# A change to a kernel

A Trainium2 kernel in raw Bass. Each change is traced through the code before it is run; then its result is given, and at the end why.

## The inputs

From the reference program:

~~~python
D_MODEL = 1024
BATCH = 1
SEQ = 512
DEPTH = 1
DEC_BATCH = 1
DEC_SEQ = 256
PAST_LEN = 128
MLA_HEADS = 8
MLA_NOPE_DIM = 64
MLA_ROPE_DIM = 32
MLA_V_DIM = 64
Q_LORA_RANK = 256
KV_LORA_RANK = 128
ROPE_THETA = 10000.0
DIFF_HEADS = 4
DIFF_HEAD_DIM = 64
MLA_WIDTH = MLA_HEADS * MLA_V_DIM
DIFF_WIDTH = DIFF_HEADS * 2 * DIFF_HEAD_DIM
MIX_WIDTH = MLA_WIDTH + DIFF_WIDTH
IN_SIZES = (Q_LORA_RANK, KV_LORA_RANK, MLA_ROPE_DIM, DIFF_WIDTH, DIFF_WIDTH, DIFF_WIDTH)
IN_WIDTH = Q_LORA_RANK + KV_LORA_RANK + MLA_ROPE_DIM + 3 * DIFF_WIDTH
N_EXPERTS = 16
N_GROUPS = 4
EXPERTS_PER_GROUP = N_EXPERTS // N_GROUPS
TOP_K = 2
D_FF_EXPERT = 512
Q_BLOCK = 128
LN_EPS = 1e-5
RMS_EPS = 1e-6
ALPHA = (2 * DEPTH) ** 0.25
BETA = (8 * DEPTH) ** -0.25
kernel_name = "hybrid_mla_diffattn_grouped_moe_encoder"
_drawn_inputs = setup_inputs
def setup_inputs(seed: int = 0) -> dict:
    key = jax.random.key(seed)
    ks = jax.random.split(key, 26)
    def nrm(k, shape, scale):
        return jax.random.normal(k, shape, jnp.float32) * scale
    return {
        'x_prompt': nrm(ks[0], (BATCH, SEQ, D_MODEL), 1.0),
        'x_sample': nrm(ks[1], (DEC_BATCH, DEC_SEQ, D_MODEL), 1.0),
        'ln0_g': 1.0 + nrm(ks[2], (D_MODEL,), 0.01),
        'ln0_b': nrm(ks[3], (D_MODEL,), 0.01),
        'w_in': nrm(ks[4], (DEPTH, D_MODEL, IN_WIDTH), D_MODEL ** -0.5),
        'g_q': 1.0 + nrm(ks[5], (DEPTH, Q_LORA_RANK), 0.01),
        'g_kv': 1.0 + nrm(ks[6], (DEPTH, KV_LORA_RANK), 0.01),
        'w_uq': nrm(ks[7], (DEPTH, Q_LORA_RANK, MLA_HEADS * (MLA_NOPE_DIM + MLA_ROPE_DIM)), Q_LORA_RANK ** -0.5),
        'w_ukv': nrm(ks[8], (DEPTH, KV_LORA_RANK, MLA_HEADS * (MLA_NOPE_DIM + MLA_V_DIM)), KV_LORA_RANK ** -0.5),
        'lam_q1': nrm(ks[9], (DEPTH, DIFF_HEAD_DIM), 0.1),
        'lam_k1': nrm(ks[10], (DEPTH, DIFF_HEAD_DIM), 0.1),
        'lam_q2': nrm(ks[11], (DEPTH, DIFF_HEAD_DIM), 0.1),
        'lam_k2': nrm(ks[12], (DEPTH, DIFF_HEAD_DIM), 0.1),
        'g_sub': 1.0 + nrm(ks[13], (DEPTH, 2 * DIFF_HEAD_DIM), 0.01),
        'w_o': nrm(ks[14], (DEPTH, MIX_WIDTH, D_MODEL), BETA * MIX_WIDTH ** -0.5),
        'ln1_g': 1.0 + nrm(ks[15], (DEPTH, D_MODEL), 0.01),
        'ln1_b': nrm(ks[16], (DEPTH, D_MODEL), 0.01),
        'w_router': nrm(ks[17], (D_MODEL, N_EXPERTS), D_MODEL ** -0.5),
        'b_router': nrm(ks[18], (N_EXPERTS,), 0.01),
        'w_gate': nrm(ks[19], (DEPTH, N_EXPERTS, D_MODEL, D_FF_EXPERT), D_MODEL ** -0.5),
        'w_up': nrm(ks[20], (DEPTH, N_EXPERTS, D_MODEL, D_FF_EXPERT), D_MODEL ** -0.5),
        'w_down': nrm(ks[21], (DEPTH, N_EXPERTS, D_FF_EXPERT, D_MODEL), BETA * D_FF_EXPERT ** -0.5),
        'ln2_g': 1.0 + nrm(ks[22], (DEPTH, D_MODEL), 0.01),
        'ln2_b': nrm(ks[23], (DEPTH, D_MODEL), 0.01),
    }
def setup_inputs(seed=0):
    import zlib
    import numpy as np
    out = dict(_drawn_inputs(seed))
    spreads = {}
    factors = {'g_q': 8.0,
     'g_kv': 8.0,
     'lam_q1': 3.614,
     'lam_k1': 8.0,
     'g_sub': 19.67,
     'ln1_b': 2.783,
     'ln2_g': 31.836,
     'ln2_b': 32.84,
     'lam_q2': 3.068,
     'lam_k2': 4.484}
    for name, (base, spread) in spreads.items():
        noise = np.random.default_rng([zlib.crc32(name.encode()), seed]).standard_normal(out[name].shape)
        drawn = base * np.exp(spread * noise) if base else spread * noise
        out[name] = __import__('jax').numpy.asarray(drawn.astype(out[name].dtype))
    for name, factor in factors.items():
        out[name] = (out[name] * factor).astype(out[name].dtype)
    return out
~~~

## The kernel

This version passes the check below. Parts that the changes do not touch are left out, as marked.

~~~python
import math
import concourse.bass as bass
from concourse import mybir
F = mybir.dt.float32
FR = mybir.dt.float32r
I32 = mybir.dt.int32
ALU = mybir.AluOpType
ACT = mybir.ActivationFunctionType
AX = mybir.AxisListType.X
P = 128
D = 1024
KD = D // P
# ... lines 13 to 27 left out
FF = 512
# ... lines 29 to 38 left out
def encoder_trunk(nc, x_prompt, x_sample, ln0_g, ln0_b, w_in, g_q, g_kv, w_uq, w_ukv, lam_q1, lam_k1,
                  lam_q2, lam_k2, g_sub, w_o, ln1_g, ln1_b, w_router, b_router, w_gate, w_up, w_down,
# ... lines 41 to 43 left out
    def at(name, kb, shape, dt=F):
        n = 1
        for s in shape[1:]:
            n *= s
        assert base + kb * KB + (2 if dt == mybir.dt.bfloat16 else 4) * n <= nc.sbuf_usable_end, name
        return nc.alloc_sbuf_tensor_at(name, list(shape), dt, offset=base + int(kb * KB))
# ... lines 50 to 63 left out
    ident = small("ident", [P, P])
# ... lines 65 to 71 left out
    psum = [nc.alloc_psum_tensor(f"bank{i}", [P, 512], F) for i in range(8)]
# ... lines 73 to 122 left out
    dqk = [[at(f"{n}{i}", ((78, 81, 84, 87), (96, 99, 114, 117))[i][j], [P, TOK], FR)
            for j, n in enumerate(("dq_h", "dq_l", "dk_h", "dk_l"))] for i in range(2)]
    dvv = [[at(f"{n}{i}", ((90, 93), (120, 123))[i][j], [P, NT, P], FR) for j, n in enumerate(("dv_h", "dv_l"))] for i in range(2)]
# ... lines 126 to 200 left out
    def wait(eng, semaphore, value):
        if not isinstance(value, int) or value > 0:
            eng.wait_ge(semaphore, value)
            if eng is nc.gpsimd and not isinstance(value, int):
                eng.sem_inc(s_passed, 1)
# ... lines 206 to 238 left out
        if h == 3:
            bank_order[4] += [("V", 1, tp) for tp in range(3)]
        if h in BLOCK_OF:
            bank_order[4].append(("B", BLOCK_OF[h], 0))
        if h + 2 < HEADS:
            bank_order[5] += [("K", h + 2, 0), ("K", h + 2, 1), ("Q", h + 2, 0), ("Q", h + 2, 1)]
        if h in BLOCK_OF:
            bank_order[5].append(("B", BLOCK_OF[h], 1))
    bank_of = {g: b for b in FILL_BANKS for g in bank_order[b]}
    nth = {g: i for b in FILL_BANKS for i, g in enumerate(bank_order[b])}
    nth_high = {g: i for b in FILL_BANKS for i, g in enumerate([g for g in bank_order[b] if g[0] != "Q"])}
    nth_q = {("Q", h, x): 2 * h + x for h in range(HEADS) for x in range(2)}
    def wait_filled(eng, g):
        eng.wait_ge(s_f[bank_of[g]], nth[g] + 1)
    def wait_high(eng, g):
        eng.wait_ge(s_fh[bank_of[g]], nth_high[g] + 1)
    def wait_released(eng, g):
        eng.wait_ge(s_fr[bank_of[g]], nth[g] + 1)
    def filled(g):
        bank = psum[bank_of[g]]
        if g[0] == "v":
            return bank[:], dv_st[g[1] % 2][0][:], dv_st[g[1] % 2][1][:]
        if g[0] == "V":
            vs = slice(2 * g[2], 2 * g[2] + 2)
            return bank[:].rearrange("p (t n) -> p t n", t=2), v_h[g[1]][:, vs, :], v_l[g[1]][:, vs, :]
        t0, n, _ = SEQS[g[2]]
        if g[0] == "B":
            return bank[:, 0:n], st_h[:, t0:t0 + n], st_l[:, t0:t0 + n]
        i = g[1] % 2
        r = slice(NOPE * i, NOPE * i + NOPE)
        return bank[r, 0:n], k_h[i][r, t0:t0 + n], k_l[i][r, t0:t0 + n]
    MT = HEADS * NT
    DT = DH * NT
    Z0 = MT + 1
    def mtile(g):
        h, i = g // NT, g % NT
        x = int(i >= NT_P)
        return h, x, SEQS[x][1], SEQS[x][2], i - NT_P * x
    def dtile(g):
        h, i = g // NT, g % NT
        x = int(i >= NT_P)
        return h, x, SEQS[x][1], SEQS[x][2], i - NT_P * x
    def unit_last(w):
        return (w // 2) * NT + (NT_P if w % 2 == 0 else NT) - 1
    def mla_free(h, x):
        return NT * (h - 2) + (NT_P if x == 0 else NT)
    B_PIECES = {2: (0, 0, 0, 7), 3: (0, 0, 7, 15), 5: (0, 0, 15, 17), 0: (-1, 0, 17, 24)}
    B_LATE = {0: (-1, 1, 0, 8), 1: (-1, 1, 8, 24)}
    KQ_SLOTS = {2: ("K", 0), 3: ("K", 1), 4: ("Q", 0), 5: ("Q", 1)}
    O_EARLY, O_LATE, O_ADDS_FIRST, O_ADDS_LAST = {}, {}, {}, {}
    for k in range(0, 4, 2):
        z = 3 + 3 * (k // 2)
        O_EARLY[z], O_LATE[z], O_ADDS_FIRST[z + 1] = ((k, 0, 6),), ((k, 6, 12),), k
        O_LATE[z + 1], O_EARLY[z + 2], O_ADDS_LAST[z + 2] = ((k + 1, 0, 6),), ((k + 1, 6, 12),), k + 1
    WO_SLOTS = {15: 0, 16: 1, 17: 2, 21: 3}
    for k in range(4, 12):
        z = 9 + 2 * (k - 4)
        O_EARLY[z], O_LATE[z], O_EARLY[z + 1], O_ADDS_LAST[z + 1] = ((k, 0, 4),), ((k, 4, 8),), ((k, 8, 12),), k
    W_BANKS = (7, 4)
    ln1g_sb = at("ln1g_sb", 30, [P, D])
# ... lines 299 to 305 stand in the diff
    wh_ = {X: [at(f"e{X}h{i}", kb + 4 * i, [P, 2 * FF], FR) for i in range(4)] for X, kb in (("U", 6), ("D", 38), ("G", 126))}
    wl_ = {X: [at(f"e{X}l{i}", kb + 4 * i, [P, 2 * FF], FR) for i in range(4)] for X, kb in (("U", 22), ("D", 54))}
    wl_["G"] = [at(f"eGl{i}", (142, 146, 182, 186)[i], [P, 2 * FF], FR) for i in range(4)]
    x1_rows = nc.dram_tensor("x1_rows", (TOK + P, D), F).ap()
    acc_rows = nc.dram_tensor("acc_rows", (TOK + P, D), F).ap()
    cursor = [150 * KB]
    def tmp(name, shape, dt=F):
        n = 4
        for v in shape[1:]:
            n *= v
        off = cursor[0]
        cursor[0] += (n + 31) // 32 * 32
        assert cursor[0] <= 162 * KB, name
        return nc.alloc_sbuf_tensor_at(name, list(shape), dt, offset=base + off)
    BF = mybir.dt.bfloat16
    wr_sb = tmp("wr_sb", [P, KD, NE])
    br_sb = tmp("br_sb", [P, NE])
    before = tmp("before", [P, P], BF)
    ones = tmp("ones", [P, P], BF)
    i128 = tmp("i128", [P, P], BF)
    i32a = tmp("i32a", [P, P], I32)
    itile = tmp("itile", [P, MAX_TILES])
    iexp = tmp("iexp", [P, NE])
    iexp_up = tmp("iexp_up", [P, NE])
    unit = tmp("unit", [P, NE])
    prow = tmp("prow", [P, 1])
    padrow = tmp("padrow", [P, 1])
    tile_base = tmp("tile_base", [P, 2, NT])
    sg = tmp("sg", [P, NT, NE])
    bs = tmp("bs", [P, NT, NE])
    beat = tmp("beat", [P, NT * NG, EPG, EPG])
    rank = tmp("rank", [P, NT, NE])
    top2 = tmp("top2", [P, NT, NE])
    gscore = tmp("gscore", [P, NT, NG])
    gbeat = tmp("gbeat", [P, NT, NG, NG])
    grank = tmp("grank", [P, NT * NG])
    gsel = tmp("gsel", [P, NT * NG])
    picks = tmp("picks", [P, 2, NT, NE])
    prod = tmp("prod", [P, 2, NT, NE])
    prod2 = tmp("prod2", [P, 2, NT, NE])
    member = tmp("member", [P, NT + 1, NE], BF)
    more = tmp("more", [P, NE])
    upto = tmp("upto", [P, NE])
    cnt_i = tmp("cnt_i", [P, NE], I32)
    first_more = tmp("first_more", [P, NE])
    r1 = tmp("r1", [P, NT])
    gate = tmp("gate", [P, 2, NT])
    place = tmp("place", [P, 2, NT])
    place_i = tmp("place_i", [P, 2, NT], I32)
    blk = tmp("blk", [P, 2, NT])
    low = tmp("low", [P, 2, NT])
    row_less_low = tmp("row_less_low", [P, 2, NT])
    exp_of = tmp("exp_of", [P, 2, NT])
    tile_of = tmp("tile_of", [P, 2, NT])
    idx_f = tmp("idx_f", [P, MAX_TILES])
    le = tmp("le", [1, MAX_MORE + 1, NE])
    te_f = tmp("te_f", [1, MAX_TILES])
    hot = at("hot", 162, [P, 2 * NT, P], BF)
    in_tile = at("in_tile", 165, [P, 2 * NT, MAX_TILES])
    vals = at("vals", 167, [P, 2 * NT, 2, MAX_TILES], BF)
    gate_part = at("gate_part", 172, [P, 3, 2 * NT], BF)
    gate_rest = at("gate_rest", 173, [P, 2, 2 * NT])
    gate_vals = at("gate_vals", 174, [P, 2 * NT, 3, MAX_TILES], BF)
    idx_tab = small("idx_tab", [P, MAX_TILES], I32)
    gate_tab = small("gate_tab", [P, MAX_TILES])
    tile_expert = small("tile_expert", [1, MAX_TILES], I32)
    n_more_sb = small("n_more_sb", [1, 1], I32)
    s_ln1w, s_rt = sem("ln1_weights_landed"), sem("router_weights_landed")
    s_x1 = sem("x1_ready")
    s_x1t, s_x1e, s_log = sem("x1_transposed"), sem("x1T_ready"), sem("logits")
    s_ax, s_x1st, s_stored = sem("scaled_x1"), sem("x1_stored"), [sem(f"scaled_x1_stored{i}") for i in range(2)]
    s_zrow, s_zst = sem("zero_rows"), sem("zero_rows_stored")
    s_consts = sem("router_constants")
    s_rexp, s_member, s_prefix = sem("router_exp"), sem("router_members"), sem("router_prefix")
    s_hot, s_vals, s_slots = sem("one_hots"), sem("one_hot_values"), sem("slot_table")
    s_gvals, s_gslots = sem("one_hot_gates"), sem("slot_gates")
# ... lines 382 to 392 stand in the diff
    idx_g = small("idx_g", [P, 1], I32)
    s_idxtab, s_idxg, s_gather = sem("index_table_ready"), sem("gather_index"), sem("rows_gathered")
    def gather_rows():
        nc.gpsimd.indirect_dma_start(out=xg[:], out_offset=None, in_=x1_rows,
                                     in_offset=bass.IndirectOffsetOnAxis(ap=idx_g[:, 0:1], axis=0),
                                     bounds_check=TOK + P - 1, oob_is_err=False).then_inc(s_gather, 16)
    def diff_banks(g):
        return ((0, 1), (7, 4))[g % 2]
    turned_probs = psum[5]
    def out_bank(g):
        return psum[(6, 2)[g % 2]][:, 0:P]
    def mix_parts(n, c):
        return ((mixM_h, mixM_l), (mixD_h, mixD_l))[n][0][:, c, :], ((mixM_h, mixM_l), (mixD_h, mixD_l))[n][1][:, c, :]
    def front_sync(sp):
        def load_x(t):
            src = x_prompt[0, t * P:(t + 1) * P, :] if t < NT_P else x_sample[0, (t - NT_P) * P:(t - NT_P + 1) * P, :]
            sp.dma_start(res[:, t, :], src).then_inc(s_x[t], 16)
        def load_block(b):
            if b >= 2:
                wait_filled(sp, ("B", b - 2, 1))
            sp.dma_start(wb_raw[b % 2][:].rearrange("p (c n) -> p c n", c=KD), w_in_v[:, :, block_cols(b)]).then_inc(s_wb[b % 2], 16)
        def load_q_weights(p):
            if p >= 2:
                wait_filled(sp, ("Q", 2 * p - 3, 1))
            else:
                sp.wait_ge(s_c, NT)
            sp.dma_start(mq_raw[p % 2][:], w_uq_v[:, :, 2 * p:2 * p + 2, :]).then_inc(s_mq[p % 2], 16)
        def store_x(t):
            sp.wait_ge(s_xln, t + 1)
            sp.dma_start(xln_rows[t * P:(t + 1) * P, :], res[:, t, :]).then_inc(s_xst, 16)
        def store_v(t):
            wait_released(sp, ("v", t))
            for j in range(2):
                sp.dma_start(dv_rows[j][t * P:(t + 1) * P, :], f32(dv_st[t % 2][j][:])).then_inc(s_vst[t % 2], 16)
        def store_block(b):
            wait_released(sp, ("B", b, 0))
            wait_released(sp, ("B", b, 1))
            for j, t in enumerate((st_h, st_l)):
                sp.dma_start(dqk_rows[j][b], f32(t[:])).then_inc(s_bst, 16)
        def load_diff(h):
            for j in range(4):
                sp.dma_start(f32(dqk[h % 2][j][:]), dqk_rows[j % 2][2 * h + j // 2]).then_inc(s_dop[h % 2], 16)
            for j in range(2):
                sp.dma_start(f32(dvv[h % 2][j][:]), dv_rows[j][:, h * P:(h + 1) * P].rearrange("(t p) n -> p t n", p=P)
                             ).then_inc(s_dop[h % 2], 16)
        def load_wo(n):
            for c in range(4):
                sp.dma_start(wo_raw[n][c][:], w_o[0, (4 * n + c) * P:(4 * n + c + 1) * P, :]).then_inc(s_wo[n], 16)
        load_x(0)
        sp.dma_start(ln_g[:], bcast(ln0_g, D)).then_inc(s_lng, 16)
        sp.dma_start(ln_b[:], bcast(ln0_b, D)).then_inc(s_lnb, 16)
        for i in range(2):
            cs = slice(4 * i, 4 * i + 4)
            sp.dma_start(wc_raw[:, cs, :], w_in_v[:, cs, 0:CW]).then_inc(s_wc[i], 16)
            if i == 0:
                load_x(1)
        for i in range(2):
            cs = slice(4 * i, 4 * i + 4)
            sp.dma_start(wv_raw[:, cs, :], w_in_v[:, cs, CW + 2 * DW:CW + 3 * DW]).then_inc(s_wv[i], 16)
            load_x(2 + i)
# ... lines 453 to 460 left out
        for i, v in enumerate((lam_q1, lam_k1, lam_q2, lam_k2)):
# ... lines 462 to 514 left out
    def front_pe(pe):
        def transpose_x(t):
            pe.wait_ge(s_xln, t + 1)
            for hf in range(2):
                q = 2 * t + hf
                wait(pe, s_tl, q - 1)
                for j in range(4):
                    c = 4 * hf + j
                    last = nc.tensor.transpose(psum[q % 2][:, j * P:(j + 1) * P], res[:, t, c * P:(c + 1) * P], ident[:])
# ... lines 524 to 529 left out
        def highs_first(pairs):
            return [p for i, p in enumerate(pairs) if i % 3 < 2] + pairs[2::3]
# ... lines 532 to 576 left out
        def turn_c(p):
# ... lines 578 to 584 left out
            for i in range(nt):
                t = t0 // P + i
                src = craw[:, t, j * P:(j + 1) * P] if j < 3 else krd[:, t, :, :].rearrange("p a n -> p (a n)")
                last = nc.tensor.transpose(psum[6 + p % 2][:, i * P:(i + 1) * P], src, ident[:])
# ... lines 589 to 639 left out
        def turn_probs(g):
# ... lines 641 to 644 left out
            for j in range(mtile(g)[3]):
                js = slice(j * P, (j + 1) * P)
                t = nc.tensor.transpose(psum[2 + g % 2][:, js], me[g % NME][:, js], ident[:])
            t.then_inc(m_pt, 1)
        def product(w, js):
# ... lines 650 to 657 left out
            pairs = three([(v_h[h // 4][:, t, vs], v_l[h // 4][:, t, vs], pT_h[x][:, j, :], pT_l[x][:, j, :])
                           for j, t in enumerate(range(SEQS[x][0] // P, SEQS[x][0] // P + nk))])
# ... lines 660 to 703 left out
        def diff_turn_probs(g):
# ... lines 705 to 708 left out
            for j in range(dtile(g)[3]):
                js = slice(j * P, (j + 1) * P)
                t = nc.tensor.transpose(turned_probs[:, js], pp[g % 2][:, js], ident[:])
# ... lines 712 to 723 left out
        def diff_turn_output(g):
            pe.wait_ge(s_osb, g + 1)
            nc.tensor.transpose(out_bank(g), o_sb[g % 2][:], ident[:]).then_inc(s_ot, 1)
# ... lines 727 to 1053 left out
    def front_pool(pool):
# ... lines 1055 to 1065 left out
        def low(out, raw, hi):
            return nc.gpsimd.tensor_tensor(out, raw, f32(hi), ALU.subtract)
# ... lines 1068 to 1112 left out
        nc.gpsimd.memset(ident[:], 0.0).then_inc(s_ident, 1)
        nc.gpsimd.memset(minus_half[:], -0.5).then_inc(s_ident, 1)
        pool.wait_ge(s_ident, 2)
        nc.gpsimd.affine_select(out=ident[:], in_=ident[:], compare_op=ALU.not_equal, fill=1.0, base=0,
# ... lines 1117 to 1153 left out
    def front_dve(dve):
# ... lines 1155 to 1178 left out
        def c_variance(t):
            dve.wait_ge(s_cq, 2 * t + 2)
            for i, n in enumerate((QR, KVR)):
# ... lines 1182 to 1368 left out
                ln_shift(t + 1)
            c_variance(t - 1)
            if t != 4:
                low(("v", (0, 1, None, 2)[t - 2]))
            if t == 2:
                dve.wait_ge(s_const, CONSTS)
                lv = lam_in[:].rearrange("p (a b) n -> p a b n", b=2)
                then(nc.vector.tensor_tensor(lam_prod[:], lv[:, :, 0, :], lv[:, :, 1, :], ALU.mult))
                nc.vector.reduce_sum(lam_s[:], lam_prod[:], axis=AX).then_inc(s_lam, 1)
            if t == 4:
                dve.wait_ge(s_lam, 2)
                then(nc.vector.tensor_tensor(lam_col[:], lam_e[:, 0:1], lam_e[:, 1:2], ALU.subtract))
                nc.vector.tensor_scalar_add(lam_col[:], lam_col[:], LAM_INIT).then_inc(s_lam, 1)
                dve.wait_ge(s_const, CONSTS)
                nc.vector.tensor_scalar_mul(gsub_col[:], gsub_col[:], 1.0 - LAM_INIT)
            if t == NT - 1:
                rotate(0)
        c_normed(4)
        c_variance(5)
        c_normed(5)
        rotate(1)
        low(("v", 3))
        c_low(0)
        c_low(1)
        c_low(2)
        c_low(3)
        low(("v", 4))
        low(("v", 5))
        for p in range(4, 8):
            c_low(p)
        low(("B", 0, 0))
        low(("B", 0, 1))
        low(("K", 0, 0))
        low(("K", 0, 1))
        q_rotated(0, 0)
        q_rotated(0, 1)
        low(("V", 0, 0))
        low(("V", 0, 1))
        low(("K", 1, 0))
        maximum(0)
        low(("K", 1, 1))
        low(("V", 0, 2))
        q_rotated(1, 0)
        maximum(1)
        reciprocal(0)
        low(("B", 1, 0))
        maximum(2)
        reciprocal(1)
        q_rotated(1, 1)
        for s in range(MT + 3):
            if s == 1:
                low(("B", 1, 1))
            mla_slot(s)
            if s >= Z0 - 4:
                diff_slot(s - Z0)
        for z in range(MT + 3 - Z0, DT + 4):
            diff_slot(z)
    with nc.Block() as block:
        @block.sync
        def _(sp):
# ... lines 1429 to 1435 stand in the diff
            sp.wait_ge(s_pv, DT)
# ... lines 1437 to 1451 stand in the diff
                sp.dma_start(acc_rows[t * P:(t + 1) * P, :], ax[t % 2][:]).then_inc(s_stored[t % 2], 16)
            sp.wait_ge(s_zst, 32)
            for i in range(2):
                sp.wait_ge(s_stored[i], 16 * (NT // 2))
# ... lines 1456 to 1467 stand in the diff
            def turn_x1(t):
                pe.wait_ge(s_x1, t + 1)
                pe.wait_ge(s_bias, 2 * DT)
                wait(pe, s_x1e, 2 * t)
                for hf in range(2):
                    for j in range(4):
                        c = 4 * hf + j
                        last = nc.tensor.transpose(psum[hf][:, j * P:(j + 1) * P], res[:, t, c * P:(c + 1) * P], ident[:])
                    last.then_inc(s_x1t, 1)
            def logits(t):
                pe.wait_ge(s_x1e, 2 * t + 2)
                pe.wait_ge(s_rt, 32)
                pe.wait_ge(s_y, 12)
                for c in range(KD):
                    last = nc.tensor.matmul(psum[2][:, t * NE:(t + 1) * NE], x1T[:, c, :], wr_sb[:, c, :],
                                            start=(c == 0), stop=(c == KD - 1))
                last.then_inc(s_log, 1)
            for k in range(16, 18):
                front_o_part(k, 0, 12)
            turn_x1(0)
            for t in range(3, NT):
                front_o_part(12 + 2 * t, 0, 12)
                front_o_part(13 + 2 * t, 0, 12)
                logits(t - 3)
                turn_x1(t - 2)
            logits(NT - 3)
            turn_x1(NT - 2)
            logits(NT - 2)
            turn_x1(NT - 1)
            logits(NT - 1)
            pe.wait_ge(s_member, 1)
            pe.wait_ge(s_consts, 1)
            pe.wait_ge(s_y, 24)
            m = member[:].rearrange("p t e -> p (t e)")
            nc.tensor.matmul(psum[3][:, 0:(NT + 1) * NE], before[:], m, start=True, stop=False)
            for d in range(1, NT + 1):
                last = nc.tensor.matmul(psum[3][:, d * NE:(NT + 1) * NE], ones[:], m[:, 0:(NT + 1 - d) * NE], start=False,
                                        stop=(d == NT))
            last.then_inc(s_prefix, 1)
            pe.wait_ge(s_vals, 1)
            for n in range(2 * NT):
                pe.wait_ge(s_hot, n + 1)
                last = nc.tensor.matmul(psum[5][:, 0:2 * MAX_TILES], hot[:, n, :], vals[:, n].rearrange("p a b -> p (a b)"),
                                        start=(n == 0), stop=(n == 2 * NT - 1))
            last.then_inc(s_slots, 1)
            pe.wait_ge(s_gvals, 1)
            for n in range(2 * NT):
                last = nc.tensor.matmul(psum[7][:, 0:3 * MAX_TILES], hot[:, n, :],
                                        gate_vals[:, n].rearrange("p a b -> p (a b)"), start=(n == 0), stop=(n == 2 * NT - 1))
            last.then_inc(s_gslots, 1)
        @block.scalar
        def _(act):
# ... lines 1520 to 1526 stand in the diff
                if t == NT - 1:
                    act.wait_ge(s_o, 24)
                    high0("G", range(3))
                act.wait_ge(s_x1, t + 1)
                if t >= 2:
                    act.wait_ge(s_stored[t % 2], 16 * (t // 2))
                for hf in range(2):
                    act.wait_ge(s_x1t, 2 * t + hf + 1)
                    wait(act, s_log, t)
                    nc.scalar.activation(x1T[:, 4 * hf:4 * hf + 4, :], psum[hf][:].rearrange("p (c n) -> p c n", c=4),
                                         ACT.Copy).then_inc(s_x1e, 1)
                if t == NT - 1:
                    high0("G", range(3, 4))
                nc.scalar.activation(ax[t % 2][:], res[:, t, :], ACT.Copy, scale=ALPHA).then_inc(s_ax, 1)
            act.wait_ge(s_log, NT)
            nc.scalar.activation(sg[:], psum[2][:, 0:NT * NE].rearrange("p (t e) -> p t e", t=NT), ACT.Exp,
                                 scale=-1.0).then_inc(s_rexp, 1)
            act.wait_ge(s_x1st, 16 * NT)
            act.wait_ge(s_ax, NT)
            act.wait_ge(s_x1t, 2 * NT)
            high0("U", range(4))
            act.wait_ge(s_stored[0], 16 * (NT // 2))
            high0("D", range(4))
        @block.gpsimd
        def _(pool):
            n = [0]
            def done(ins):
                n[0] += 1
                ins.then_inc(s_pool2, 1)
                pool.wait_ge(s_pool2, n[0])
            s_pool2 = sem("router_pool_step")
            front_pool(pool)
            pool.wait_ge(s_pv, DT)
            nc.gpsimd.memset(ax[1][:], 0.0).then_inc(s_zrow, 1)
            done(nc.gpsimd.memset(before[:], 1.0))
            nc.gpsimd.memset(ones[:], 1.0)
            nc.gpsimd.memset(unit[:], 1.0)
            nc.gpsimd.memset(beat[:], 0.0)
            nc.gpsimd.memset(gbeat[:], 0.0)
            nc.gpsimd.memset(member[:], 0.0)
            done(nc.gpsimd.affine_select(out=before[:], in_=before[:], compare_op=ALU.is_gt, fill=0.0, base=0,
                                         pattern=[[1, P]], channel_multiplier=-1))
            def counted(dst, pattern, base0, mult):
                w = 1
                for _, k in pattern:
                    w *= k
                done(nc.gpsimd.iota(i32a[:, 0:w], pattern=pattern, base=base0, channel_multiplier=mult))
                done(nc.gpsimd.tensor_copy(dst, i32a[:, 0:w]))
            counted(i128[:], [[1, P]], 0, 0)
            counted(itile[:], [[1, MAX_TILES]], 0, 0)
            counted(iexp[:], [[1, NE]], 0, 0)
            counted(iexp_up[:], [[1, NE]], 1 - NE, 0)
            counted(prow[:], [[1, 1]], 0, 1)
            counted(padrow[:], [[1, 1]], TOK, 1)
            counted(tile_base[:].rearrange("p a t -> p (a t)"), [[0, 2], [P, NT]], -TOK, 0)
            nc.gpsimd.memset(te_f[:], 0.0).then_inc(s_consts, 1)
            for t in range(NT):
                pool.wait_ge(s_var, NT + t + 1)
                nc.gpsimd.tensor_tensor(rstd[:, t:t + 1], mv[:, t, 1:2], minus_half[:, 0:1], ALU.pow).then_inc(s_rstd, 1)
# ... lines 1586 to 1592 left out
        def _(dve):
# ... lines 1594 to 1612 left out
            for i in range(4):
                dve.wait_ge(s_hi["G"], i + 1)
                nc.vector.tensor_tensor(wl_["G"][i][:], raw["G"][i][:], f32(wh_["G"][i][:]), ALU.subtract).then_inc(s_lo["G"], 1)
# ... lines 1616 to 1713 left out
            then(tt(prod[:].rearrange("p a t e -> p a (t e)"), picks[:].rearrange("p a t e -> p a (t e)"), scores, ALU.mult))
            dve.wait_ge(s_slots, 1)
            then(ts(idx_f[:], psum[5][:, 0:MAX_TILES], padrow[:], None, ALU.add))
            tt(idx_tab[:], idx_f[:], psum[5][:, MAX_TILES:2 * MAX_TILES], ALU.add).then_inc(s_idxtab, 1)
            a = step(tt(le[:], upto[0:1, :].unsqueeze(1).to_broadcast([1, MAX_MORE + 1, NE]),
                        itile[0:1, 0:MAX_MORE + 1].unsqueeze(2).to_broadcast([1, MAX_MORE + 1, NE]), ALU.is_le))
            b = step(reduce(flat(gate), both(prod), axis=AX, op=ALU.add))
            dve.wait_ge(s_dve, a)
            reduce(te_f[:, NE:MAX_TILES], le[:], axis=AX, op=ALU.add)
            a = step(nc.vector.tensor_copy(te_f[:, 0:NE], iexp[0:1, :]))
            dve.wait_ge(s_dve, b)
            b = step(tt(r1[:], gate[:, 0, :], gate[:, 1, :], ALU.add))
            dve.wait_ge(s_dve, a)
            a = step(nc.vector.tensor_scalar_min(te_f[:], te_f[:], NE - 1.0))
            dve.wait_ge(s_dve, b)
            b = step(nc.vector.reciprocal(r1[:], r1[:]))
            dve.wait_ge(s_dve, a)
            nc.vector.tensor_copy(tile_expert[:], te_f[:])
            nc.vector.tensor_copy(n_more_sb[:], upto[0:1, NE - 1:NE])
            dve.wait_ge(s_dve, b)
            then(tt(gate[:], gate[:], r1[:].unsqueeze(1).to_broadcast([P, 2, NT]), ALU.mult))
            then(nc.vector.tensor_copy(gate_part[:, 0, :], flat(gate)))
            then(tt(gate_rest[:, 0, :], flat(gate), gate_part[:, 0, :], ALU.subtract))
            then(nc.vector.tensor_copy(gate_part[:, 1, :], gate_rest[:, 0, :]))
            then(tt(gate_rest[:, 1, :], gate_rest[:, 0, :], gate_part[:, 1, :], ALU.subtract))
            then(nc.vector.tensor_copy(gate_part[:, 2, :], gate_rest[:, 1, :]))
            for j in range(3):
                last = tt(gate_vals[:, :, j, :], in_tile[:], gate_part[:, j, :].unsqueeze(2).to_broadcast(full), ALU.mult)
            last.then_inc(s_gvals, 1)
    s_ln2w = sem("ln2_weights_landed")
    ln2g_sb = at("ln2g_sb", 150, [P, D])
    ln2b_sb = at("ln2b_sb", 154, [P, D])
    gsil = at("gsil", 170, [P, FF])
    hid = at("hid", 172, [P, FF])
    hT_h = at("hT_h", 174, [P, FF], FR)
    hT_l = at("hT_l", 176, [P, FF], FR)
    yg = at("yg", 178, [P, D])
    xgT_h = at("xgT_h", 162, [P, KD, P], FR)
    xgT_l = at("xgT_l", 166, [P, KD, P], FR)
    idx_s = small("idx_s", [P, 1], I32)
    gate_col = small("gate_col", [P, 1])
    s_used = {X: sem(f"e{X}_used") for X in "GUD"}
    used0 = {"G": 0, "U": 0, "D": 4}
    s_idxs, s_gcol, s_scatter = sem("scatter_index"), sem("gate_column"), sem("rows_added")
    s_tx, s_xh, s_xl = sem("xg_transposed"), sem("xgT_high"), sem("xgT_low")
    s_silu, s_hid = sem("silu"), sem("hidden")
    s_ht, s_hh, s_hl = sem("hidden_transposed"), sem("hT_high"), sem("hT_low")
    s_yg, s_gtab = sem("expert_rows"), sem("gate_table_ready")
    s_acc = s_x
    def first_iteration(t):
        return isinstance(t, int) and t == 1
    def iterate(eng, iteration):
        count = eng.value_load(n_more_sb[0:1, 0:1], min_val=0, max_val=MAX_MORE) + NE
        iteration(1, False)
        with eng.Fori(2, count - 1) as t:
            iteration(t, False)
        iteration(count - 1, True)
        return count
    with nc.Block() as block:
        @block.sync
# ... lines 1774 to 1791 stand in the diff
                load("U", t + 1)
                load("G", t + 2)
                load("D", t + 1)
            load("U", count - 1)
            load("D", count - 1)
            sp.dma_start(ln2g_sb[:], bcast(ln2_g[0], D)).then_inc(s_ln2w, 16)
            sp.dma_start(ln2b_sb[:], bcast(ln2_b[0], D)).then_inc(s_ln2w, 16)
            sp.wait_ge(s_scatter, 16 * count)
            for t in range(NT):
                sp.dma_start(res[:, t, :], acc_rows[t * P:(t + 1) * P, :]).then_inc(s_acc[t], 16)
# ... lines 1802 to 1808 stand in the diff
                for hf in range(2):
                    for j in range(4):
                        c = 4 * hf + j
                        last = nc.tensor.transpose(psum[4 + hf][:, j * P:(j + 1) * P], xg_chunk(c), ident[:])
                    last.then_inc(s_tx, 1)
            def inner(X, t, units):
                out = psum["GU".index(X)][:]
                for i in units:
                    if i == 0:
                        wait(pe, s_silu if X == "G" else s_hid, t)
                    wait(pe, s_xl, 2 * t + 1 + i // 2)
                    wait(pe, s_lo[X], 4 * t + i + 1)
                    for j in range(2):
                        c, cs = 2 * i + j, slice(j * FF, (j + 1) * FF)
                        nc.tensor.matmul(out, xgT_h[:, c, :], wh_[X][i][:, cs], start=(c == 0), stop=False)
# ... lines 1824 to 1834 stand in the diff
                wait(pe, s_yg, t)
                for c in range(4):
                    wait(pe, s_lo["D"], 4 * t + c + 1)
                    cs = slice(c * P, (c + 1) * P)
                    for n in range(2):
                        out, ns = psum[2 + n][:], slice(n * FF, (n + 1) * FF)
                        nc.tensor.matmul(out, hT_h[:, cs], wh_["D"][c][:, ns], start=(c == 0), stop=False)
                        nc.tensor.matmul(out, hT_l[:, cs], wh_["D"][c][:, ns], start=False, stop=False)
                        last = nc.tensor.matmul(out, hT_h[:, cs], wl_["D"][c][:, ns], start=False, stop=(c == 3))
                    last.then_inc(s_used["D"], 1)
            def iteration(t, last):
                inner("G", t, (0, 1))
                turn_h(t - 1)
                inner("G", t, (2, 3))
                down(t - 1)
                if not last:
                    turn_x(t + 1)
                inner("U", t, range(4))
            pe.sem_inc(s_used["D"], used0["D"])
            turn_x(0)
            inner("G", 0, range(4))
            turn_x(1)
            inner("U", 0, range(4))
            count = iterate(pe, iteration)
            turn_h(count - 1)
            down(count - 1)
        @block.scalar
# ... lines 1862 to 1868 stand in the diff
                wait(act, s_tx, 2 * t + hf + 1)
                wait(act, s_used["U"], 4 * t - 2 + 2 * hf)
                nc.scalar.activation(xgT_h[:, 4 * hf:4 * hf + 4, :], psum[4 + hf][:].rearrange("p (c n) -> p c n", c=4),
                                     ACT.Copy).then_inc(s_xh, 1)
            def silu(t):
                wait(act, s_used["G"], 4 * t + 4)
                wait(act, s_hid, t)
                nc.scalar.activation(gsil[:], psum[0][:], ACT.Silu).then_inc(s_silu, 1)
            def h_high(t):
                wait(act, s_ht, t + 1)
                wait(act, s_used["D"], used0["D"] + 4 * t)
                nc.scalar.activation(hT_h[:], psum[6][:], ACT.Copy).then_inc(s_hh, 1)
            def rows(t):
                wait(act, s_used["D"], used0["D"] + 4 * t + 4)
                wait(act, s_gcol, t + 1)
                wait(act, s_scatter, 16 * t)
                nc.scalar.activation(yg[:, 0:FF], psum[2][:], ACT.Copy, scale=gate_col[:])
                nc.scalar.activation(yg[:, FF:D], psum[3][:], ACT.Copy, scale=gate_col[:]).then_inc(s_yg, 1)
            def iteration(t, last):
                x_high(t, 1)
                if not first_iteration(t):
                    high("D", t - 1, (2, 3))
                h_high(t - 1)
                high("U", t)
                silu(t)
                if not last:
                    high("G", t + 1)
                rows(t - 1)
                high("D", t, (0, 1))
                if not last:
                    x_high(t + 1, 0)
            x_high(0, 0)
            x_high(0, 1)
            silu(0)
            high("G", 1)
            x_high(1, 0)
            count = iterate(act, iteration)
            high("D", count - 1, (2, 3))
            h_high(count - 1)
            rows(count - 1)
        @block.vector
        def _(dve):
            def low_part(X, t, units=range(4)):
                for i in units:
                    wait(dve, s_hi[X], 4 * t + i + 1)
                    nc.vector.tensor_tensor(wl_[X][i][:], raw_of(X, t, i)[:], f32(wh_[X][i][:]), ALU.subtract).then_inc(s_lo[X], 1)
            def x_low(t, hf):
                wait(dve, s_xh, 2 * t + hf + 1)
                hs = slice(4 * hf, 4 * hf + 4)
                nc.vector.tensor_tensor(xgT_l[:, hs, :], psum[4 + hf][:].rearrange("p (c n) -> p c n", c=4),
                                        f32(xgT_h[:, hs, :]), ALU.subtract).then_inc(s_xl, 1)
            def hidden(t):
                wait(dve, s_silu, t + 1)
                wait(dve, s_used["U"], 4 * t + 4)
                wait(dve, s_ht, t)
                nc.vector.tensor_tensor(hid[:], gsil[:], psum[1][:], ALU.mult).then_inc(s_hid, 1)
            def h_low(t):
                wait(dve, s_hh, t + 1)
                nc.vector.tensor_tensor(hT_l[:], psum[6][:], f32(hT_h[:]), ALU.subtract).then_inc(s_hl, 1)
            def iteration(t, last):
# ... lines 1929 to 1938 left out
                if not last:
                    low_part("G", t + 1)
# ... lines 1941 to 1949 left out
            low_part("G", 1)
# ... lines 1951 to 1960 left out
        def _(pool):
            def gather(t):
                wait(pool, s_gather, 16 * t)
                nc.gpsimd.tensor_copy(idx_g[:], idx_tab[:, bass.ds(t, 1)]).then_inc(s_idxg, 1)
# ... lines 1965 to 1967 left out
            def add_rows(t):
                wait(pool, s_yg, t)
                nc.gpsimd.tensor_copy(gate_col[:], gate_tab[:, bass.ds(t, 1)]).then_inc(s_gcol, 1)
                wait(pool, s_scatter, 16 * t)
                nc.gpsimd.tensor_copy(idx_s[:], idx_tab[:, bass.ds(t, 1)]).then_inc(s_idxs, 1)
                wait(pool, s_idxs, t + 1)
                wait(pool, s_yg, t + 1)
                pool.indirect_dma_start(out=acc_rows, out_offset=bass.IndirectOffsetOnAxis(ap=idx_s[:, 0:1], axis=0),
# ... lines 1976 to 2065 left out
_INS = ["x_prompt", "x_sample", "ln0_g", "ln0_b", "w_in", "g_q", "g_kv", "w_uq", "w_ukv", "lam_q1", "lam_k1",
        "lam_q2", "lam_k2", "g_sub", "w_o", "ln1_g", "ln1_b", "w_router", "b_router", "w_gate", "w_up",
        "w_down", "ln2_g", "ln2_b"]
# ... lines 2069 to 2083 left out
~~~

## The check

Each version is built for the chip and then run in the instruction-level simulator with its race detector on. The run must end, and the outputs must be finite and agree with the reference within bounds. A version can fail by a data race, a semaphore race, a deadlock, NaN or inf, wrong values, a read of memory that it has not written, or a refusal by the build. The simulator fills memory that was never written with NaN and refuses most reads of bytes that still belong to an earlier tile.

## Change 1, to the kernel above

~~~diff
--- before.py
+++ after.py
@@ -299,7 +299,9 @@
     ln1b_sb = at("ln1b_sb", 34, [P, D])
     ax = [at(f"ax{i}", (38, 198)[i], [P, D]) for i in range(2)]
     x1T = at("x1T", 202, [P, KD, P])
-    raw = {X: [at(f"raw{X}{i}", 78 + 16 * n + 4 * i, [P, 2 * FF]) for i in range(4)] for n, X in enumerate("GUD")}
+    raw_pair = {X: [at(f"pair{X}{h}", 78 + 16 * n + 8 * h, [P, 4 * FF]) for h in range(2)] for n, X in enumerate("GUD") if n}
+    raw = {X: [raw_pair[X][i // 2][:, i % 2 * 2 * FF:(i % 2 + 1) * 2 * FF] for i in range(4)] for X in "UD"}
+    raw["G"] = [at(f"rawG{i}", 78 + 4 * i, [P, 2 * FF]) for i in range(4)]
     raw_g2 = [at(f"rawG2{i}", (70, 194, 198, 202)[i], [P, 2 * FF]) for i in range(4)]
     def raw_of(X, t, i):
         return raw_g2[i] if X == "G" and isinstance(t, int) and t == 2 else raw[X][i]
@@ -382,11 +384,15 @@
     s_hi = {X: sem(f"e{X}_high") for X in "GUD"}
     s_lo = {X: sem(f"e{X}_low") for X in "GUD"}
     s_raw = {X: [sem(f"raw{X}{i}_landed") for i in range(4)] for X in "GUD"}
-    def unit_src(X, e, i):
+    def pair_src(X, e, h):
         if X == "D":
-            return w_down[0, bass.ds(e, 1), i * P:(i + 1) * P, :].rearrange("a p n -> p (a n)")
-        w = w_gate if X == "G" else w_up
-        return w[0, bass.ds(e, 1), 2 * i * P:(2 * i + 2) * P, :].rearrange("a (p c) n -> p (a c n)", c=2)
+            return w_down[0, bass.ds(e, 1), 2 * h * P:(2 * h + 2) * P, :].rearrange("a (p c) n -> p (a c n)", c=2)
+        return w_up[0, bass.ds(e, 1), 4 * h * P:(4 * h + 4) * P, :].rearrange("a (p c) n -> p (a c n)", c=4)
+    def gate_src(e, i):
+        rows = w_gate[0, bass.ds(e, 1), 4 * (i // 2) * P:(4 * (i // 2) + 4) * P, :].rearrange("a (p c) n -> p a c n", c=4)
+        return rows[:, :, 2 * (i % 2):2 * (i % 2) + 2, :].rearrange("p a c n -> p (a c n)")
+    def landed(X, i):
+        return s_raw[X][i if X == "G" else i // 2]
     def unit_dst(X, i, t=0):
         return raw_of(X, t, i)[:]
     xg = at("xg", 190, [P, D])
@@ -1429,7 +1435,7 @@
             front_sync(sp)
             sp.wait_ge(s_pv, 3 * NT)
             for i in range(3):
-                sp.dma_start(unit_dst("G", i), unit_src("G", 0, i)).then_inc(s_raw["G"][i], 16)
+                sp.dma_start(unit_dst("G", i), gate_src(0, i)).then_inc(s_raw["G"][i], 16)
             sp.wait_ge(s_o, 12)
             sp.dma_start(ln1g_sb[:], bcast(ln1_g[0], D)).then_inc(s_ln1w, 16)
             sp.dma_start(ln1b_sb[:], bcast(ln1_b[0], D)).then_inc(s_ln1w, 16)
@@ -1437,15 +1443,15 @@
             sp.dma_start(wr_sb[:], w_router.rearrange("(c p) n -> p c n", p=P)).then_inc(s_rt, 16)
             sp.dma_start(br_sb[:], bcast(b_router, NE)).then_inc(s_rt, 16)
             for X in "UD":
-                for i in range(4):
-                    sp.dma_start(unit_dst(X, i), unit_src(X, 0, i)).then_inc(s_raw[X][i], 16)
+                for h in range(2):
+                    sp.dma_start(raw_pair[X][h][:], pair_src(X, 0, h)).then_inc(s_raw[X][h], 16)
             sp.wait_ge(s_zrow, 1)
             sp.dma_start(x1_rows[TOK:TOK + P, :], ax[1][:]).then_inc(s_zst, 16)
             sp.dma_start(acc_rows[TOK:TOK + P, :], ax[1][:]).then_inc(s_zst, 16)
             for t in range(NT):
                 if t == NT - 1:
                     sp.wait_ge(s_o, 24)
-                    sp.dma_start(unit_dst("G", 3), unit_src("G", 0, 3)).then_inc(s_raw["G"][3], 16)
+                    sp.dma_start(unit_dst("G", 3), gate_src(0, 3)).then_inc(s_raw["G"][3], 16)
                 sp.wait_ge(s_x1, t + 1)
                 sp.dma_start(x1_rows[t * P:(t + 1) * P, :], res[:, t, :]).then_inc(s_x1st, 16)
                 sp.wait_ge(s_ax, t + 1)
@@ -1456,12 +1462,12 @@
             sp.wait_ge(s_x1st, 16 * NT)
             for i in range(4):
                 sp.wait_ge(s_lo["G"], i + 1)
-                sp.dma_start(unit_dst("G", i), unit_src("G", 1, i)).then_inc(s_raw["G"][i], 16)
+                sp.dma_start(unit_dst("G", i), gate_src(1, i)).then_inc(s_raw["G"][i], 16)
             sp.wait_ge(s_o, 24)
             sp.wait_ge(s_log, NT)
             for i in range(4):
                 sp.wait_ge(s_raw["G"][i], 32)
-                sp.dma_start(unit_dst("G", i, 2), unit_src("G", 2, i)).then_inc(s_raw["G"][i], 16)
+                sp.dma_start(unit_dst("G", i, 2), gate_src(2, i)).then_inc(s_raw["G"][i], 16)
         @block.tensor
         def _(pe):
             front_o_part = front_pe(pe)
@@ -1520,7 +1526,7 @@
             front_act(act)
             def high0(X, units):
                 for i in units:
-                    act.wait_ge(s_raw[X][i], 16)
+                    act.wait_ge(landed(X, i), 16)
                     nc.scalar.activation(wh_[X][i][:], raw[X][i][:], ACT.Copy).then_inc(s_hi[X], 1)
             act.wait_ge(s_zst, 32)
             for t in range(NT):
@@ -1774,18 +1780,21 @@
         def _(sp):
             def load(X, t):
                 e = sp.value_load(tile_expert[0:1, bass.ds(t, 1)], min_val=0, max_val=NE - 1)
-                for i in range(4):
+                for i in range(4) if X == "G" else (1, 3):
                     sp.wait_ge(s_lo[X], 4 * t + i - 3)
-                    sp.dma_start(unit_dst(X, i), unit_src(X, e, i)).then_inc(s_raw[X][i], 16)
+                    if X == "G":
+                        sp.dma_start(unit_dst(X, i), gate_src(e, i)).then_inc(s_raw[X][i], 16)
+                    else:
+                        sp.dma_start(raw_pair[X][i // 2][:], pair_src(X, e, i // 2)).then_inc(s_raw[X][i // 2], 16)
             for X in "UD":
-                for i in range(4):
-                    sp.wait_ge(s_lo[X], i + 1)
-                    sp.dma_start(unit_dst(X, i), unit_src(X, 1, i)).then_inc(s_raw[X][i], 16)
+                for h in range(2):
+                    sp.wait_ge(s_lo[X], 2 * h + 2)
+                    sp.dma_start(raw_pair[X][h][:], pair_src(X, 1, h)).then_inc(s_raw[X][h], 16)
             load("U", 2)
             for i in range(4):
                 sp.wait_ge(s_raw["G"][i], 48)
                 sp.wait_ge(s_lo["G"], 4 + i + 1)
-                sp.dma_start(unit_dst("G", i), unit_src("G", 3, i)).then_inc(s_raw["G"][i], 16)
+                sp.dma_start(unit_dst("G", i), gate_src(3, i)).then_inc(s_raw["G"][i], 16)
             load("D", 2)
             count = sp.value_load(n_more_sb[0:1, 0:1], min_val=0, max_val=MAX_MORE) + NE
             with sp.Fori(2, count - 2) as t:
@@ -1802,7 +1811,7 @@
         @block.tensor
         def _(pe):
             def xg_chunk(c):
-                return xg[:].rearrange("p (i m j) -> p i j m", i=4, j=2)[:, c // 2, c % 2, :]
+                return xg[:].rearrange("p (h m k) -> p h k m", h=2, k=4)[:, c // 4, c % 4, :]
             def turn_x(t):
                 wait(pe, s_gather, 16 * t + 16)
                 wait(pe, s_xl, 2 * t)
@@ -1824,11 +1833,13 @@
                         nc.tensor.matmul(out, xgT_l[:, c, :], wh_[X][i][:, cs], start=False, stop=False)
                         last = nc.tensor.matmul(out, xgT_h[:, c, :], wl_[X][i][:, cs], start=False, stop=(c == KD - 1))
                     last.then_inc(s_used[X], 1)
+            def hid_chunk(c):
+                return hid[:].rearrange("p (h m k) -> p h k m", h=2, k=2)[:, c // 2, c % 2, :]
             def turn_h(t):
                 wait(pe, s_hid, t + 1)
                 wait(pe, s_hl, t)
                 for j in range(4):
-                    last = nc.tensor.transpose(psum[6][:, j * P:(j + 1) * P], hid[:, j * P:(j + 1) * P], ident[:])
+                    last = nc.tensor.transpose(psum[6][:, j * P:(j + 1) * P], hid_chunk(j), ident[:])
                 last.then_inc(s_ht, 1)
             def down(t):
                 wait(pe, s_hl, t + 1)
@@ -1862,7 +1873,7 @@
         def _(act):
             def high(X, t, units=range(4)):
                 for i in units:
-                    wait(act, s_raw[X][i], 16 * t + 16)
+                    wait(act, landed(X, i), 16 * t + 16)
                     wait(act, s_used[X], used0[X] + 4 * t + i - 3)
                     nc.scalar.activation(wh_[X][i][:], raw_of(X, t, i)[:], ACT.Copy).then_inc(s_hi[X], 1)
             def x_high(t, hf):
~~~

### Trace

1. Hunks in order.
 - `raw`: U and D become two `[P, 4*FF]` tensors each, with `raw[X][i]` a column half of one; G keeps four tensors.
 - Sources: `unit_src` gives way to `pair_src` (U, D) and `gate_src` (G); `landed` maps unit to semaphore.
 - First block SP: G loads use `gate_src`; U and D load two pairs, incrementing `s_raw[X][0..1]`.
 - `high0`: waits on `landed(X, i)`.
 - Second block SP: `load` waits with i in (1, 3) for U and D; expert 1 preload goes by pairs.
 - PE: `xg_chunk` regrouped, new `hid_chunk` in `turn_h`.
 - ACT `high`: waits on `landed`.

2. Addresses. U has n=1: pairs at 78+16=94 and 102 KB. D has n=2: 110 and 118 KB. Each is 4*512*4 = 8192 bytes per partition, so D ends at 126 KB, where `wh_["G"]` starts. Unit 1 of U is columns 1024..2047 of `pairU0`, byte 94+4=98 KB, the old address. Unit 3 of D is 118+4=122 KB, also the old one. G remains at 78, 82, 86, 90. No byte moves. `raw[X][i]` is now a view, and its users take `[:]` of it, which slices a view again and keeps its shape `[P, 1024]`.

3. U row order. `pair_src("U", e, h)` takes rows 512h..512h+511 as `(p c)`, c=4, so partition p, column c*512+n holds row 512h+4p+c. The merged row is 4*512=2048 elements, matching the pair. Unit i in half h=i//2 covers c = 2(i%2)+j, j in {0,1}. PE uses chunk c=2i+j with `wh_[X][i][:, j*FF:(j+1)*FF]`. For i=3, j=1: chunk 7, row 512+4p+3.

4. Does `xg_chunk` follow? `"p (h m k) -> p h k m"`, h=2, k=4, m=128: chunk c takes columns 512(c//4)+4m+c%4. Chunk 7 gives 512+4m+3, chunk 2 gives 4m+2, and unit 1, j=0 in step 3 gives c=2, row 4p+2. Contraction rows agree for U at each chunk, since c//4 = i//2 and c%4 = 2(i%2)+j.

5. Does G agree, given that it shares the same transposed `xg`? `gate_src(e, i)` views 512(i//2)+4p+c as `p a c n`, then slices c to 2(i%2)..+2. For i=3: rows 512+4p+2 and 512+4p+3, chunks 6 and 7. The merge `(a c n)` has a of size 1, c step 512 and n step 1, so a contiguous run of 1024 elements per partition with partition step 2048. Every G load in the diff (experts 0, 1, 2, 3 and the loop) uses it, so no tile mixes the old order with the new.

6. Down projection. `pair_src("D", e, h)`: row 256h+2p+c at column c*1024+n; 2*1024 fills the pair. Unit i: h=i//2, c=i%2. `hid_chunk(j)`: columns 256(j//2)+2m+j%2. For j=3: 256+2m+1, and unit 3 holds rows 256+2p+1. `down` pairs `hT_h[:, cs]` of chunk c with `wh_["D"][c]`, so chunk and unit match. The output of `turn_h` stays at `psum[6][:, j*P:(j+1)*P]`; the new operand has step 2 in the free dimension only, and `xg_chunk` step 4. The Trainium skill's SBUF page says partitions come from dim 0 and later dims are element steps, which both views obey. `hid` is wholly written by the DVE multiply before `s_hid` t+1, so a strided read finds no unwritten byte.

7. Landing semaphores. One pair load adds 16 to `s_raw[X][h]`. For U, i=0 and 1 wait on index 0, i=2 and 3 on index 1. Tile 0: 16; tile 1: 32; tile t: 16t+16, what `high` asks. Can two loads on one semaphore be in flight, letting increments mingle, as the DMA page of the Trainium skill warns? Load t+1 of pair 0 waits for `s_lo` of both units of tile t, each low waits on `s_hi`, and each high waits on the full 16t+16. So load t has wholly landed before load t+1 is issued.

8. Overwrite. Preload of expert 1: `wait_ge(s_lo[X], 2 * h + 2)`, values 2 and 4, meaning units 0,1 and then 2,3 of tile 0 have been subtracted. `load` for U and D, t=2: 4*2+1-3=6 for pair 0 and 4*2+3-3=8 for pair 1; six means tile 1 units 0 and 1 are done, eight all four. A middle trip with t=9 gives 34 and 36; 34 = 8*4+2. The ACT reader of the same raw bytes is ordered ahead because `low_part` waits on `s_hi[X]`. The last load, count-1, follows the same formula. G retains i in 0..3 and its old values.

9. Could waiting for the second unit before loading the first close a cycle? ACT does `high("D", t, (0, 1))` late in iteration t and `(2, 3)` in iteration t+1. Pair 0 of tile t+1 needs D lows 0,1 of tile t, driven by the late high of iteration t; pair 1 needs lows 2,3, driven by iteration t+1. `high("D", t+1, (0, 1))` comes after both on ACT and needs pair 0 alone. This grouping coincides with the split at unit 2. For U, `high("U", t)` issues all four units in one go, so tile t+1 waits only on finished work of tile t. SP's last wait in each `load` is the old i=3 value, so later loads on SP are held by nothing new. The DVE order for D and U is in left-out lines.

10. First loads. U and D pairs go out on SP after `s_pv` DT and the other printed waits, at the position of the old loads, into the same bytes; `raw` pair areas overlapped front buffers such as `dqk[1]` at 96 KB, whose readers end before `s_pv` DT. `high0("U")` waits `landed` 16, per pair. `s_raw["U"][2]` and `[3]` exist unused, and no printed wait names them. A left-out use of `unit_src` cannot be ruled out or assumed.

11. Build rules. Pair DMA rows are 8192 bytes, one contiguous run per partition, outer dim 128, far beneath the 65,535 descriptors per engine. The runtime expert index passes through `bass.ds(e, 1)` as before, with the later c slice adding a constant offset.

12. Forecast. The permutations agree for G, U and D, and the semaphore counts agree at first, middle and last trips. The riskiest new access is the pair DMA overwriting a unit that ACT or DVE still reads; `for i in range(4) if X == "G" else (1, 3)` with `4 * t + i - 3` closes it by waiting for the pair's second unit. The version is expected to pass.

Verdict before the run: it passes the check (chance of passing: 91 in 100).

### Result

The version passed the check. It also gave the right result on a Trainium2 chip.

## Why change 1 passed

A near version read memory that it had not written, or went out of bounds:

~~~text
RuntimeError: Attempt to read data for sbuf tensor rawU0_203 (id: 160) accessed memory that's potentially conflicting with
  - pairU0_291 (line 49, 
~~~

From that version to this one:

~~~diff
--- before.py
+++ after.py
@@ -300,5 +300,7 @@
     ax = [at(f"ax{i}", (38, 198)[i], [P, D]) for i in range(2)]
     x1T = at("x1T", 202, [P, KD, P])
-    raw = {X: [at(f"raw{X}{i}", 78 + 16 * n + 4 * i, [P, 2 * FF]) for i in range(4)] for n, X in enumerate("GUD")}
+    raw_pair = {X: [at(f"pair{X}{h}", 78 + 16 * n + 8 * h, [P, 4 * FF]) for h in range(2)] for n, X in enumerate("GUD") if n}
+    raw = {X: [raw_pair[X][i // 2][:, i % 2 * 2 * FF:(i % 2 + 1) * 2 * FF] for i in range(4)] for X in "UD"}
+    raw["G"] = [at(f"rawG{i}", 78 + 4 * i, [P, 2 * FF]) for i in range(4)]
     raw_g2 = [at(f"rawG2{i}", (70, 194, 198, 202)[i], [P, 2 * FF]) for i in range(4)]
     def raw_of(X, t, i):
@@ -383,5 +385,4 @@
     s_lo = {X: sem(f"e{X}_low") for X in "GUD"}
     s_raw = {X: [sem(f"raw{X}{i}_landed") for i in range(4)] for X in "GUD"}
-    raw_pair = {X: [at(f"pair{X}{h}", 78 + 16 * n + 8 * h, [P, 4 * FF]) for h in range(2)] for n, X in enumerate("GUD") if n}
     def pair_src(X, e, h):
         if X == "D":
~~~

The pass rests most narrowly on the name under which bytes are read. A pair load writes `raw_pair[X][h][:]`, while `high0` and `high` read `raw[X][i][:]` or `raw_of(X, t, i)[:]`. The line `raw = {X: [raw_pair[X][i // 2][:, i % 2 * 2 * FF:(i % 2 + 1) * 2 * FF] ...` makes each U or D unit a column view of the tensor that the DMA writes, so writer and reader share one tensor.

The near version kept `at(f"raw{X}{i}", ...)` for all of G, U and D and allocated `raw_pair` later, over the same bytes: `pairU0` at 94 KB covers `rawU0` at 94 and `rawU1` at 98. The DMA wrote `pairU0`; a reader then used `rawU0`. The message, as far as it is printed, names these two tensors, `rawU0_203` and `pairU0_291`. The reading instruction is not named; it is likely the first `high0("U", ...)` activation. The rule comes from the check and the message: the simulator refuses most reads, under a different name, of bytes that belong to another tensor, even at the right address.

Two other risks close in printed code. Rows are permuted alike in `pair_src`, `gate_src` and `xg_chunk`, and for D in `hid_chunk`; a pair reload waits for the low part of both of its units.

The trace in hindsight. The forecast was right. Steps 3 to 6 (row orders) and 7 to 9 (counts 16t+16, 4t-2 and 4t) carry the pass. Step 2 saw that "`raw[X][i]` is now a view" but used it only for shape and address, so the aliasing rule that broke the near version was not drawn out; step 12 ranked the pair overwrite as riskiest instead. Step 10's "whose readers end before `s_pv` DT" rests on left-out lines, as does the DVE order in step 9; the run found no race or deadlock. Step 10's doubt about a left-out call of `unit_src` is settled for every line that ran. The chip result was right; no chip result is shown for the near version.

To carry over. When a DMA is widened to fill several fixed-address buffers at once, check that the readers use views of the very tensor the DMA writes, not separately named tensors at the same addresses.
